# A change to a kernel

A Trainium2 kernel in raw Bass. Each change is traced through the code before it is run; then its result is given, and at the end why.

## The inputs

From the reference program:

~~~python
D_MODEL = 1024
BATCH = 1
SEQ = 1024
DEPTH = 1
MIX_WIDTH = D_MODEL
ATTN_WIDTH = MIX_WIDTH // 2
RET_WIDTH = MIX_WIDTH - ATTN_WIDTH
HEAD_DIM = 64
N_Q_HEADS = ATTN_WIDTH // HEAD_DIM
N_KV_HEADS = 2
GQA_GROUP = N_Q_HEADS // N_KV_HEADS
WINDOW = 128
BLOCK = 128
RET_HEADS = 4
RET_DK = RET_WIDTH // RET_HEADS
RET_DV = RET_WIDTH // RET_HEADS
CHUNK = 128
D_FF = 4 * D_MODEL
EPS = 1e-6
NEG_INF = -1e30
IN_SPLITS = (ATTN_WIDTH, N_KV_HEADS * HEAD_DIM, N_KV_HEADS * HEAD_DIM, RET_HEADS * RET_DK, RET_HEADS * RET_DK, RET_HEADS * RET_DV, RET_WIDTH)
IN_WIDTH = ATTN_WIDTH + 2 * N_KV_HEADS * HEAD_DIM + 2 * RET_HEADS * RET_DK + RET_HEADS * RET_DV + RET_WIDTH
kernel_name = 'hybrid_swa_sink_retention_adaln_block'
_drawn_inputs = setup_inputs
def setup_inputs(seed: int = 0) -> dict:
    key = jax.random.key(seed)
    ks = jax.random.split(key, 14)
    f32 = jnp.float32
    def normal(k, shape, scale):
        return jax.random.normal(k, shape, f32) * scale
    return {
        'x': normal(ks[0], (BATCH, SEQ, D_MODEL), 1.0),
        'c': normal(ks[1], (BATCH, D_MODEL), 1.0),
        'norm1_g': 1.0 + normal(ks[2], (DEPTH, D_MODEL), 0.05),
        'norm2_g': 1.0 + normal(ks[3], (DEPTH, D_MODEL), 0.05),
        'w_ada': normal(ks[4], (DEPTH, D_MODEL, 6 * D_MODEL), 0.5 * D_MODEL ** -0.5),
        'b_ada': normal(ks[5], (DEPTH, 6 * D_MODEL), 0.02),
        'w_in': normal(ks[6], (DEPTH, D_MODEL, IN_WIDTH), D_MODEL ** -0.5),
        'q_norm_g': 1.0 + normal(ks[7], (DEPTH, HEAD_DIM), 0.05),
        'k_norm_g': 1.0 + normal(ks[8], (DEPTH, HEAD_DIM), 0.05),
        'sinks': normal(ks[9], (DEPTH, N_Q_HEADS), 0.5),
        'ret_norm_g': 1.0 + normal(ks[10], (DEPTH, RET_WIDTH), 0.05),
        'w_out': normal(ks[11], (DEPTH, MIX_WIDTH, D_MODEL), MIX_WIDTH ** -0.5),
        'w_mlp1': normal(ks[12], (DEPTH, D_MODEL, D_FF), D_MODEL ** -0.5),
        'w_mlp2': normal(ks[13], (DEPTH, D_FF, D_MODEL), D_FF ** -0.5),
    }
def setup_inputs(seed=0):
    import zlib
    import numpy as np
    out = dict(_drawn_inputs(seed))
    spreads = {}
    factors = {'norm1_g': 3.787,
     'q_norm_g': 8.0,
     'k_norm_g': 8.0,
     'sinks': 200.0,
     'ret_norm_g': 7.364,
     'norm2_g': 8.0}
    for name, (base, spread) in spreads.items():
        noise = np.random.default_rng([zlib.crc32(name.encode()), seed]).standard_normal(out[name].shape)
        drawn = base * np.exp(spread * noise) if base else spread * noise
        out[name] = __import__('jax').numpy.asarray(drawn.astype(out[name].dtype))
    for name, factor in factors.items():
        out[name] = (out[name] * factor).astype(out[name].dtype)
    return out
~~~

## The kernel

This version passes the check below. Parts that the changes do not touch are left out, as marked.

~~~python
from contextlib import ExitStack
import concourse.bass as bass
from concourse import mybir
F32 = mybir.dt.float32
F32R = mybir.dt.float32r
ALU = mybir.AluOpType
ACT = mybir.ActivationFunctionType
AX_X = mybir.AxisListType.X
P = 128
D = 1024
S = 1024
KT = D // P
NB = S // P
HALF = 512
HEAD = 64
NQ, NKV = 8, 2
GQA = NQ // NKV
RH = 4
FF = 4 * D
EPS = 1e-6
IN_W = 2816
TK, TV, TQ, RQ, RK, RG, RV = 0, 1, 2, 6, 10, 14, 18
N_PROJ = IN_W // P
N_OUT = D // P
# ... lines 25 to 27 left out
T_A = N_PROJ
T_B = T_A + N_OUT
T_M = T_B + N_OUT
# ... lines 31 to 54 left out
def hybrid_layer(nc, x, c, norm1_g, norm2_g, w_ada, b_ada, w_in, q_norm_g, k_norm_g, sinks,
                 ret_norm_g, w_out, w_mlp1, w_mlp2, consts, x_spill, out):
    ctx = ExitStack()
    with ctx:
        KB = 1024
        BASE = 16512
        ACTS, REG, WTS, TMP = BASE, BASE + 64 * KB, BASE + 160 * KB, BASE + 184 * KB
# ... lines 62 to 66 left out
        proj = at("proj", [N_PROJ, S], REG + 8 * KB)
# ... lines 68 to 88 left out
        xin = at("xin", [XS, D], REG)
        xt = at("xt", [KT, S], REG + 44 * KB)
        acc = at("acc", [4 * D], REG + 80 * KB)
        wada1 = [at(f"wada1_{k}", [2 * D], off) for k, off in enumerate(
            [REG + (4 * XS + 8 * i) * KB for i in range(3)] + [REG + 88 * KB] + [ACTS + 8 * i * KB for i in range(4)])]
        wada2 = at("wada2", [2, D], REG)
        diag = at("diag", [NB, P], TMPB)
        sqj = at("sqj", [2, D], TMPB + 4 * KB)
# ... lines 97 to 110 left out
        wo_hi = at("wo_hi", [N_OUT, HK, P], REG + 32 * KB, F32R)
        wo_lo = at("wo_lo", [N_OUT, HK, P], REG + 48 * KB, F32R)
        sq2 = at("sq2", [2, HALF], REG + 80 * KB)
        sqa = at("sqa", [2, HALF], REG + 84 * KB)
        sd2 = at("sd2", [2, HALF], REG + 88 * KB)
        rinv2 = at("rinv2", [2, HALF], REG + 92 * KB)
        ht2 = at("ht2", [2, HALF], REG + 64 * KB)
        rel = at("rel", [S], TMPB)
        rsq = at("rsq", [S], TMPB + 4 * KB)
        fin = at("fin", [S], TMPB + 8 * KB)
        ost = [at("ost0", [NB, P], TMPB + 12 * KB), at("ost1", [NB, P], TMPB)]
        ps = ctx.enter_context(nc.psum_tensor("ps", [P, 8, HALF], F32))
        ident = cst[:, C_ID:C_ID + P]
        ones = cst[:, C_ONE:C_ONE + P]
        blk = cst[:, C_BLK:C_BLK + P]
        dist = cst[:, C_DIST:C_DIST + 2 * P]
        HALVES = [slice(0, HALF), slice(HALF, S)]
        def flat(ap):
            return ap.rearrange("p a b -> p (a b)")
        def bank_pair(slot):
            return flat(ps[:, 2 * slot:2 * slot + 2, :])
        def tile_of(tensor, m):
            return flat(tensor[:, bass.ds(m, 1), :])
        def tokens(n):
            return slice(n * P, (n + 1) * P)
        def sem(name):
            return ctx.enter_context(nc.semaphore(name))
        s_cst, s_vrow, s_sink = sem("consts_loaded"), sem("vectors_loaded"), sem("sinks_loaded")
        s_c, s_id = sem("c_loaded"), sem("identity_loaded")
        s_xin = [sem(f"x_loaded_{n}") for n in range(NB)]
        s_wada1 = [sem(f"w_ada1_loaded_{k}") for k in range(KT)]
        s_wada2 = [sem(f"w_ada2_loaded_{i}") for i in range(2)]
        s_raw = [sem("raw_loaded_0"), sem("raw_loaded_1")]
        s_spill, s_out = sem("x_spilled"), [sem("out_stored_0"), sem("out_stored_1")]
        s_last = sem("last_tile_stored")
        s_back = [sem(f"x_back_{m}") for m in range(KT)]
        s_whi, s_wlo = sem("w_hi_ready"), sem("w_lo_ready")
        s_mmp, s_mma, s_mmb, s_mmm = (sem(n) for n in ("proj_done", "out_a_done", "out_b_done", "mlp_done"))
        s_evp, s_eva, s_evb, s_evm = (sem(n) for n in ("proj_stored", "out_a_added", "out_b_added", "mlp_evacuated"))
        s_vt, s_ct = sem("vec_transposed"), sem("c_act_ready")
        s_xtp, s_xt, s_ssq, s_sd = sem("x_transposed"), sem("xt_ready"), sem("x_squares"), sem("x_sd")
        s_diag, s_hnp = sem("diag_ready"), sem("x_scaled_transposed")
        s_acc, s_adat, s_adar, s_ada = (sem("ada_partial_done"), sem("ada_turned"), sem("ada_banks_read"), sem("ada_ready"))
        s_hn, s_v1, s_hi1, s_act1, s_act1p = (sem("x_over_rms"), sem("modulated"), sem("modulated_hi"),
                                              sem("modulated_lo_by_vector"), sem("modulated_lo_by_pool"))
# ... lines 156 to 162 stand in the diff
        s_pt, s_pe, s_pv, s_ao = (sem("probs_transposed"), sem("probs_t_ready"), sem("attention_done"),
                                  sem("attention_stored"))
        s_ahi, s_amix = sem("attention_hi"), sem("attention_split")
        s_rt, s_rvn, s_kdn = sem("ret_kv_transposed"), sem("ret_v_natural"), sem("ret_k_natural")
        s_in, s_inn, s_qd = sem("inner_done"), sem("inner_decayed"), sem("q_decayed")
        s_o, s_kv, s_st = sem("ret_out_done"), sem("ret_kv_done"), sem("state_ready")
        s_var, s_rsd, s_nmr, s_on = sem("ret_var"), sem("ret_sd"), sem("ret_norm_terms"), sem("ret_normed")
        s_ot, s_rvl, s_rhi, s_rmix = sem("ret_transposed"), sem("ret_gated"), sem("ret_hi"), sem("ret_split")
        s_sq2, s_sqa, s_ss2, s_sd2 = sem("x1_squares"), sem("x1_squares_summed"), sem("x1_sums"), sem("x1_sd")
        s_h2, s_hi2, s_act2 = sem("normed2"), sem("normed2_hi"), sem("normed2_split")
        s_rsq, s_hih, s_hid = sem("relu_squared"), sem("hidden_hi"), sem("hidden_ready")
        s_half, s_ftr, s_ost = sem("last_half_done"), sem("final_transposed"), sem("out_staged")
        out_t = out[0].rearrange("(b p) n -> p b n", p=P)
        block = ctx.enter_context(nc.Block())
        def wait(eng, s, v):
            if not isinstance(v, int) or v > 0:
                eng.wait_ge(s, v)
        def wait_used(eng, t, mlp=False):
            if mlp or (isinstance(t, int) and t >= T_M):
                eng.wait_ge(s_mmm, t - (T_M - 1))
            elif t >= T_A:
                eng.wait_ge(s_mma, 3 if t == T_A else 2 * min(t - T_A + 1, N_OUT))
            elif t >= 0:
                eng.wait_ge(s_mmp, t + 1)
        def n_loads(t):
            return 2 if TQ <= t < TQ + GQA or T_A <= t < T_B else 1
        def loaded(t):
            return 16 * sum(n_loads(v) for v in range(t % 2, t + 1, 2))
        def k_tiles(t):
            return HK if isinstance(t, int) and T_A <= t < T_M else KT
        def pairs(eng, t0, n, step):
            assert t0 >= T_M and t0 + 2 * n < N_TILES
            with eng.Fori(0, n) as i:
                for s in range(2):
                    step(i * 2 + (t0 + s), s, i * 16 + loaded(t0 + s + 1))
        ACC1 = KT + 1
        NU = NB * NKV
        T_ATT = TQ + GQA
        ADA_OPS = 2
        ADA_TURN = {KT * (j + 1) // ADA_OPS + 1: j for j in range(4)}
        assert max(ADA_TURN) < RV and NU == N_PROJ - T_ATT
        OUT_A = [(0, 0), (1, 0), (0, 1), (1, 1)] + [(m, half) for m in range(2, N_OUT) for half in range(2)]
        NORM2_UNITS = {N_OUT + 2: 1, N_OUT + 3: 2, N_OUT + 4: 1, N_OUT + 5: 1, N_OUT + 6: 1, N_OUT + 7: 2}
        assert sum(NORM2_UNITS.values()) == KT
        @block.sync
        def _(sp):
            sp.dma_start(vrow[V_C:V_C + KT, :], c.rearrange("b (t p) -> (b t) p", p=P)).then_inc(s_c, 16)
            sp.dma_start(cst[:, 0:C_ONE], consts[:, 0:C_ONE]).then_inc(s_id, 16)
            for k in range(KT):
                for n in range(2 * k, min(2 * k + 2, NB)):
                    if n >= XS:
                        sp.wait_ge(s_hnp, n - XS + 1)
# ... lines 215 to 221 stand in the diff
            w_out_r = w_out[0][NQ * HEAD:, :].rearrange("(k p) n -> p k n", p=P)
            w1_k = w_mlp1[0].rearrange("(k p) n -> p k n", p=P)
            w2_k = w_mlp2[0].rearrange("(q k p) n -> p q k n", p=P, q=QUARTERS)
            def load(slot, src, ks=KT):
                sp.dma_start(w_raw[:, slot, 0:ks, :], src).then_inc(s_raw[slot], 16)
            for t in range(T_M):
                wait(sp, s_wlo, t - 1)
                if TQ <= t < TQ + GQA:
                    for g in range(NKV):
                        col = (t - TQ) * HEAD
                        sp.dma_start(w_raw[:, t % 2, :, g * HEAD:(g + 1) * HEAD],
                                     w_in_q[:, :, g, col:col + HEAD]).then_inc(s_raw[t % 2], 16)
                elif t < N_PROJ:
                    col = NQ * HEAD + t * P if t < TQ else (t + RH) * P if RG <= t < RV else (
                        t - RH) * P if t >= RV else t * P
                    load(t % 2, w_in_k[:, :, col:col + P])
                elif t < T_B:
                    for g in range(NKV):
                        sp.dma_start(w_raw[g * HEAD:(g + 1) * HEAD, t % 2, 0:HK, :],
                                     w_out_q[g][:, :, tokens(t - T_A)]).then_inc(s_raw[t % 2], 16)
                else:
                    load(t % 2, w_out_r[:, :, tokens(t - T_B)], HK)
                if t == 1:
                    sp.dma_start(cst[:, C_ONE:], consts[:, C_ONE:]).then_inc(s_cst, 16)
            for q in range(QUARTERS):
                for first, src in ((T_M + q * 2 * KT, w1_k[:, :, q * D:(q + 1) * D]),
                                   (T_M + (q * 2 + 1) * KT, w2_k[:, q, :, :])):
                    with sp.Fori(0, KT // 2) as i:
                        for s in range(2):
                            sp.wait_ge(s_wlo, i * 2 + (first + s - 1))
                            load(s, src[:, :, bass.ds(i * 2 * P + s * P, P)])
            for half in range(2):
                sp.wait_ge(s_ost, KT + half)
                blocks = slice(half * NB // 2, (half + 1) * NB // 2)
                sp.dma_start(out_t[:, blocks, tokens(KT - 1)], ost[1][:, blocks, :]).then_inc(s_last, 16)
            sp.wait_ge(s_last, 32)
        @block.gpsimd
        def _(pool):
# ... lines 260 to 277 left out
            def load_ada2(u):
# ... lines 279 to 281 left out
                pool.dma_start(wada2[:, u % 2, :],
                               w_ada[0, k * P:(k + 1) * P, (2 + j) * D:(3 + j) * D]).then_inc(s_wada2[u % 2], 16)
# ... lines 284 to 328 left out
        def _(pe):
# ... lines 330 to 333 left out
            def chain(bank, slot, hi, lo, cols, ks, koff=0, before=None, wh=w_hi, wl=w_lo):
                for k in range(ks):
                    if before is not None:
                        before(k)
                    mm = passes(bank, wh[:, slot, k, :], wl[:, slot, k, :], hi[:, koff + k, cols], lo[:, koff + k, cols],
                                k == 0, k == ks - 1)
                return mm
# ... lines 341 to 343 left out
            for n in range(NB + 1):
# ... lines 345 to 350 left out
                if n:
# ... lines 352 to 355 left out
                    for k in range(KT):
                        mm = pe.matmul(ps[:, 4 + 2 * ((n - 1) % 2) + k // 4, tokens(k % 4)],
                                       xin[:, (n - 1) % XS, tokens(k)], diag[:, n - 1, :], start=True, stop=True)
                    mm.then_inc(s_hnp, 1)
# ... lines 360 to 362 left out
            def ada_turn(j, bank):
                for m in range(KT):
                    tr = pe.transpose(ps[:, bank + m // 4, tokens(m % 4)],
                                      acc[:, j * D + m * P:j * D + (m + 1) * P], ident)
# ... lines 367 to 378 left out
            def turn_v():
                pe.wait_ge(s_evp, TV + 1)
                for n in range(NB):
                    tr = pe.transpose(ps[:, 6 + n // 4, (n % 4) * P:(n % 4 + 1) * P], proj[:, TV, tokens(n)], ident)
                tr.then_inc(s_vtr, 1)
            def scores(u):
# ... lines 385 to 390 left out
                for p in range(GQA):
                    mm = pe.matmul(ps[:, 4 + p // 2, (p % 2) * 256 + lo:(p % 2) * 256 + 256],
                                   proj[rows, TQ + p, tokens(n)],
                                   proj[rows, TK, (n - 1) * P + lo:(n + 1) * P], start=True, stop=True)
                mm.then_inc(s_sc, 1)
            def probs_turn(u):
# ... lines 397 to 399 left out
                pe.wait_ge(s_adar, 2 + sum(T_ATT + u + 1 >= t for t in ADA_TURN))
# ... lines 401 to 404 left out
            def attend(u):
# ... lines 406 to 409 left out
                for b in ((0, 1) if n else (1,)):
                    mm = pe.matmul(ps[g * HEAD:(g + 1) * HEAD, 6, :], vnat[:, n - 1 + b, g * HEAD:(g + 1) * HEAD],
                                   prt[:, b, :], start=(b == 0 or n == 0), stop=(b == 1))
                mm.then_inc(s_pv, 1)
# ... lines 414 to 427 left out
                    if t == 0:
                        unit_there(KT + k)
                    if (t, k) == (1, 7):
                        pe.wait_ge(s_cst, 16)
                        qk_sums(TK)
                chain(ps[:, 2 * t + 1, :], t, act_hi, act_lo, HALVES[1], KT, 0, before).then_inc(s_mmp, 1)
            for t in range(2, N_PROJ):
                slot, u = t % 2, t - T_ATT
                pe.wait_ge(s_wlo, t + 1)
                pe.wait_ge(s_evp, t - 1)
                for half in range(2):
                    def before(k):
                        if (half, k) == (0, 4) and t <= T_ATT and t - 1 != TV:
                            qk_sums(t - 1)
                        if (half, k) == (0, 5) and t == TV + 2:
                            turn_v()
                        if (half, k) == (0, 4) and t in ADA_TURN:
                            j = ADA_TURN[t]
                            pe.wait_ge(s_acc, ACC1 + KT * (j + 1))
                            pe.wait_ge(s_vn, 1)
                            wait(pe, s_ao, u - 1)
                            ada_turn(j, 6)
# ... lines 450 to 455 stand in the diff
                if u >= 0:
                    scores(u)
            def ret_in(n):
                wait(pe, s_kdn, n)
                wait(pe, s_rvn, n)
                for h in range(RH):
                    pe.transpose(ps[:, 2, tokens(h)], proj[:, RK + h, tokens(n)], ident)
                for h in range(RH):
                    tr = pe.transpose(ps[:, 3, tokens(h)], proj[:, RV + h, tokens(n)], ident)
                tr.then_inc(s_rt, 1)
                wait(pe, s_inn, n)
                if n == 0:
                    pe.wait_ge(s_add, NU)
                for h in range(RH):
                    mm = pe.matmul(ps[:, 4, tokens(h)], proj[:, RK + h, tokens(n)], proj[:, RQ + h, tokens(n)],
                                   start=True, stop=True)
                mm.then_inc(s_in, 1)
            def ret_out(n):
                pe.wait_ge(s_kdn, n + 1)
                pe.wait_ge(s_rvn, n + 1)
                wait(pe, s_st, n)
                if n + 1 < NB:
                    for h in range(RH):
                        mm = pe.matmul(ps[:, 6, tokens(h)], kdn[:, h, :], rvn[:, h, :], start=True, stop=True)
                    mm.then_inc(s_kv, 1)
# ... lines 481 to 483 left out
                for h in range(RH):
                    bank = ps[:, 5, tokens(h)]
                    mm = pe.matmul(bank, inn[:, h, :], rvn[:, h, :], start=True, stop=(n == 0))
                    if n:
                        mm = pe.matmul(bank, qd[:, h, :], st[n % 2][:, h, :], start=False, stop=True)
                mm.then_inc(s_o, 1)
# ... lines 490 to 495 left out
            for i, (m, half) in enumerate(OUT_A):
                if half == 0 or i < 4:
                    pe.wait_ge(s_wlo, T_A + m + 1)
                if i == 0:
                    pe.wait_ge(s_evp, N_PROJ - 1)
# ... lines 501 to 505 left out
                if i == 0:
                    pe.wait_ge(s_evp, N_PROJ)
# ... lines 508 to 514 left out
                    if n >= 2:
                        ret_turn(n - 2)
                    ret_out(n - 1)
                    if n < NB:
                        ret_in(n)
            def x1_sums(half):
                pe.wait_ge(s_sqa, (half + 1) * KT)
                wait(pe, s_sd2, half)
                pe.matmul(ps[:, 4, :], ones, sqa[:, half, :], start=True, stop=True).then_inc(s_ss2, 1)
            for b in range(2 * N_OUT):
                half, m = divmod(b, N_OUT)
                if half == 0:
                    pe.wait_ge(s_wlo, T_B + m + 1)
                if b < 2:
                    pe.wait_ge(s_eva, 2 * N_OUT - 1 + b)
                elif b < 4:
                    pe.wait_ge(s_kdn if b == 2 else s_rvn, NB)
                wait(pe, s_evb, b - 3)
                if b == 0:
                    pe.wait_ge(s_rmix, NB // 2)
                if b == N_OUT:
                    pe.wait_ge(s_rmix, NB)
                def before(k):
# ... lines 538 to 544 stand in the diff
                pe.wait_ge(s_evm, t - (T_M + 1))
                for half in range(2):
                    mm = chain(ps[:, 2 * slot + half, :], slot, hi, lo, HALVES[half], KT, 0,
                               (lambda k: before(half, k)) if before else None)
                mm.then_inc(s_mmm, 1)
            for half in range(2):
                for s in range(2):
                    def before(k):
                        if s == 0:
                            pe.wait_ge(s_act2, half * KT + k + 1)
                        if (half, s, k) == (0, 0, 5):
                            x1_sums(1)
                    if half == 0:
                        pe.wait_ge(s_wlo, T_M + s + 1)
                        if s == 0:
                            pe.wait_ge(s_evb, 2 * N_OUT - 3)
                    if (half, s) == (0, 1):
                        pe.wait_ge(s_evb, 2 * N_OUT)
                    mm = chain(ps[:, 2 * s + half, :], s, act_hi, act_lo, HALVES[half], KT, 0, before)
                    if half == 1:
                        mm.then_inc(s_mmm, 1)
            for q in range(QUARTERS):
                t0 = T_M + q * 2 * KT
# ... lines 568 to 602 left out
        def _(act):
# ... lines 604 to 611 left out
            def split_next(t):
                split_hi(t + 1, (t + 1) % 2, loaded(t + 1))
# ... lines 614 to 616 left out
            for n in range(NB + 1):
                if n < NB:
# ... lines 619 to 623 left out
                    act.activation(sd8[:, n:n + 1], ss[:, n:n + 1], ACT.Sqrt, bias=eps[:, :], scale=1.0 / D).then_inc(s_sd, 1)
# ... lines 625 to 631 left out
            split_next(-1)
            split_next(0)
# ... lines 634 to 637 left out
            def qk_sd(tile):
                i = 0 if tile == TK else tile - TQ + 1
                for half in range(2):
                    u = 2 * i + half
                    act.wait_ge(s_qss, u + 1)
                    wait(act, s_riq, u - 1)
                    act.activation(sdq[:, half, :], ps[:, 4 + half, :], ACT.Sqrt, bias=eps[:, :],
                                   scale=1.0 / HEAD).then_inc(s_sdq, 1)
            def exps(u):
                i, lo = u % 2, 0 if u >= NKV else P
                act.wait_ge(s_nm, u + 1)
                for p in range(GQA):
                    act.activation(pr[i][:, p, lo:], pr[i][:, p, lo:], ACT.Exp, bias=nm[:, i, p:p + 1],
                                   accum_out=den[:, i, p:p + 1])
                act.activation(ex[:, i, :], es[:, i, :], ACT.Exp).then_inc(s_exp, 1)
            def probs_copy(u):
                b0 = 0 if u >= NKV else 1
                act.wait_ge(s_pt, u + 1)
                wait(act, s_pv, u)
                act.activation(prt[:, b0:, :], ps[:, 6 + b0:8, :], ACT.Copy).then_inc(s_pe, 1)
            def attn_store(u):
                n, g = divmod(u, NKV)
                rows = slice(g * HEAD, (g + 1) * HEAD)
                act.wait_ge(s_pv, u + 1)
                act.activation(proj[rows, TQ:TQ + GQA, tokens(n)], ps[rows, 6, :].rearrange("p (k n) -> p k n", k=GQA),
                               ACT.Copy).then_inc(s_ao, 1)
            def attn_hi(half):
                for k in range(HK):
                    act.wait_ge(s_ao, (half + 1) * NU // 2)
                    act.activation(act_hi[:, k, HALVES[half]], proj[:, TQ + k, HALVES[half]], ACT.Copy).then_inc(s_ahi, 1)
            for t in range(N_PROJ):
# ... lines 669 to 678 stand in the diff
                if u >= 1:
                    probs_copy(u - 1)
                if t == 9:
# ... lines 682 to 690 stand in the diff
                    wait(act, s_qss, 2 * i)
                    act.wait_ge(s_evp, t + 1)
                    for half in range(2):
                        act.activation(sqb[:, half, :], proj[:, t, HALVES[half]], ACT.Square).then_inc(s_sqb, 1)
                if u >= 1:
                    attn_store(u - 1)
            exps(NU - 1)
            split_next(T_A)
            def ret_v(n):
                act.wait_ge(s_rt, n + 1)
                wait(act, s_o, n)
                act.activation(flat(rvn[:, :, :]), ps[:, 3, :], ACT.Copy).then_inc(s_rvn, 1)
            def ret_hi(n):
                act.wait_ge(s_rvl, n + 1)
                act.activation(act_hi[:, HK:, tokens(n)], rvl[:, :, :], ACT.Copy).then_inc(s_rhi, 1)
            def ret_norm(n):
                act.wait_ge(s_var, n + 1)
                act.activation(rsd[:, :], mv[:, :, 1], ACT.Sqrt, bias=eps[:, :]).then_inc(s_rsd, 1)
                act.wait_ge(s_nmr, n + 1)
                wait(act, s_ot, n)
                for h in range(RH):
                    on = act.activation(onr[:, h, :], ps[:, 5, tokens(h)], ACT.Identity,
                                        bias=nmr[:, h:h + 1], scale=rri[:, h:h + 1])
                on.then_inc(s_on, 1)
            ret_v(0)
            probs_copy(NU - 1)
# ... lines 717 to 723 stand in the diff
                if n < NB:
                    ret_v(n)
                if n == N_OUT - 1:
                    act.wait_ge(s_in, NB)
# ... lines 728 to 733 stand in the diff
                act.activation(sd2[:, half, :], ps[:, 4, :], ACT.Sqrt, bias=eps[:, :], scale=1.0 / D).then_inc(s_sd2, 1)
            def norm2_hi():
                half, k = divmod(unit[0], KT)
                act.wait_ge(s_h2, unit[0] + 1)
                act.activation(act_hi[:, k, HALVES[half]], ht2[:, unit[0] % 2, :], ACT.Identity,
                               bias=ada[:, 3 * KT + k:3 * KT + k + 1]).then_inc(s_hi2, 1)
                unit[0] += 1
            for b in range(2 * N_OUT):
# ... lines 742 to 748 stand in the diff
                act.activation(sq2[:, b % 2, :], x1t[:, m, HALVES[half]], ACT.Square).then_inc(s_sq2, 1)
                if b == N_OUT + 1:
                    norm2_sd(0)
                for _ in range(NORM2_UNITS.get(b, 0)):
                    norm2_hi()
            norm2_sd(1)
            for _ in range(KT):
                norm2_hi()
            def up(q):
                t0 = T_M + q * 2 * KT
                def step(t, slot, count):
                    split_hi(t + 1, 1 - slot, count, mlp=True)
                    relu_split(t, slot, t - t0, q)
                return step
            def relu_split(t, slot, m, q):
                act.wait_ge(s_mmm, t - (T_M - 1))
                wait(act, s_rsq, m + q * KT)
                act.activation(rel[:, :], bank_pair(slot), ACT.Relu).then_inc(s_evm, 1)
                act.wait_ge(s_rsq, m + (q * KT + 1))
                act.activation(tile_of(hid_hi, m), rsq[:, :], ACT.Copy).then_inc(s_hih, 1)
            def down(t, slot, count):
                split_hi(t + 1, 1 - slot, count, mlp=True)
# ... lines 771 to 798 left out
        def _(dve):
# ... lines 800 to 812 left out
                dve.tensor_tensor(w_lo[:, slot, 0:ks, :], w_raw[:, slot, 0:ks, :], w_hi[:, slot, 0:ks, :].bitcast(F32),
                                  ALU.subtract).then_inc(s_wlo, 1)
            def split_next(t):
                split_lo(t + 1, (t + 1) % 2)
            link(dve.memset(eps[:, :], EPS))
            def ada_step(j, k, row, s_row, u):
                dve.wait_ge(s_row, u)
                if k == 0:
                    dve.tensor_scalar(j, row, ct[:, 0:1], None, ALU.mult).then_inc(s_acc, 1)
                else:
                    dve.scalar_tensor_tensor(out=j, in0=row, scalar=ct[:, k:k + 1], in1=j,
                                             op0=ALU.mult, op1=ALU.add).then_inc(s_acc, 1)
            def rms_diag(n):
                dve.wait_ge(s_sd, n + 1)
                link(dve.reciprocal(rs8[:, n:n + 1], sd8[:, n:n + 1]))
                dve.tensor_scalar(diag[:, n, :], ident, rs8[:, n:n + 1], None, ALU.mult).then_inc(s_diag, 1)
            dve.wait_ge(s_id, 16)
            dve.wait_ge(s_ct, 1)
            for k in range(KT):
                for n in range(2 * k, min(2 * k + 2, NB)):
                    rms_diag(n)
                wait(dve, s_acc, k)
                if k < KT - 1:
# ... lines 836 to 842 stand in the diff
                    link(dve.tensor_scalar(qg8[:, :], vec[:, V_QG:V_QG + 1], HEAD ** -0.5, None, ALU.mult))
                    dve.wait_ge(s_sink, 16)
                    link(dve.tensor_scalar(nsink[:, :], sink[:, :], -1.0, None, ALU.mult))
            def ada_vector(j, bank, turned):
                dst = ada[:, j * KT:(j + 1) * KT]
                dve.wait_ge(s_adat, turned)
                dve.tensor_reduce(dst, ps[:, bank:bank + 2, :].rearrange("p b (m r) -> p (b m) r", r=P), AX_X,
                                  ALU.add).then_inc(s_adar, 1)
                dve.wait_ge(s_adar, turned)
                bias = vec[:, V_BADA + j * KT:V_BADA + (j + 1) * KT]
                if j in (1, 4):
                    gain, a = (V_N1, a1) if j == 1 else (V_N2, a2)
                    link(dve.scalar_tensor_tensor(out=dst, in0=dst, scalar=1.0, in1=bias, op0=ALU.add, op1=ALU.add))
                    link(dve.tensor_tensor(a[:, :], dst, vec[:, gain:gain + KT], ALU.mult))
                else:
                    link(dve.tensor_tensor(dst, dst, bias, ALU.add))
            ada_vector(1, 2, 1)
            ada_vector(0, 0, 2)
            def low1(u):
                half, k = divmod(u, KT)
                if u % 4 == 3:
                    return
                dve.wait_ge(s_hi1, u + 1)
# ... lines 866 to 875 left out
            def qk_norm(tile):
                i = 0 if tile == TK else tile - TQ + 1
                gain = vec[:, V_KG:V_KG + 1] if tile == TK else qg8[:, 0:1]
                for half in range(2):
                    u = 2 * i + half
                    dve.wait_ge(s_sdq, u + 1)
                    wait(dve, s_qn, u - 1)
                    dve.reciprocal(riq[:, half, :], sdq[:, half, :]).then_inc(s_riq, 1)
                    dve.wait_ge(s_riq, u + 1)
                    dve.scalar_tensor_tensor(out=proj[:, tile, HALVES[half]], in0=proj[:, tile, HALVES[half]], scalar=gain,
                                             in1=riq[:, half, :], op0=ALU.mult, op1=ALU.mult).then_inc(s_qn, 1)
# ... lines 887 to 899 left out
                                              op0=ALU.mult, op1=ALU.min))
                dve.tensor_tensor(es[:, i, :], nm[:, i, :], sink[:, heads], ALU.add).then_inc(s_nm, 1)
            def normalise(u):
                i, lo = u % 2, 0 if u >= NKV else P
                dve.wait_ge(s_exp, u + 1)
                link(dve.tensor_tensor(den[:, i, :], den[:, i, :], ex[:, i, :], ALU.add))
                link(dve.reciprocal(rd[:, i, :], den[:, i, :]))
                for p in range(GQA):
                    pn = dve.tensor_scalar(pr[i][:, p, lo:], pr[i][:, p, lo:], rd[:, i, p:p + 1], None, ALU.mult)
                pn.then_inc(s_pn, 1)
            def attn_lo(half):
                for k in range(HK):
                    dve.wait_ge(s_ahi, half * HK + k + 1)
                    dve.tensor_tensor(act_lo[:, k, HALVES[half]], proj[:, TQ + k, HALVES[half]],
                                      act_hi[:, k, HALVES[half]].bitcast(F32), ALU.subtract).then_inc(s_amix, 1)
            def ada_step2(a):
                j, k = divmod(a, KT)
                dve.wait_ge(s_acc, ACC1 + a)
                ada_step(acc[:, j * D:(j + 1) * D], k, wada2[:, a % 2, :], s_wada2[a % 2], 16 * (a // 2 + 1))
            for t in range(N_PROJ):
                u = t - T_ATT
                a = ADA_OPS * (t - 1)
                if 0 <= a < 4 * KT:
# ... lines 923 to 938 stand in the diff
                dve.wait_ge(s_rt, n + 1)
                wait(dve, s_o, n)
                kdec = cst[:, C_KDEC:C_KDEC + RH].unsqueeze(2).broadcast_to([P, RH, P])
                dve.tensor_tensor(kdn[:, :, :], ps[:, 2, :].rearrange("p (h n) -> p h n", h=RH), kdec,
                                  ALU.mult).then_inc(s_kdn, 1)
            def ret_inner(n):
                dve.wait_ge(s_in, n + 1)
                dve.tensor_tensor(flat(inn[:, :, :]), ps[:, 4, :], cst[:, C_DEC:C_DEC + RH * P],
                                  ALU.mult).then_inc(s_inn, 1)
            def ret_state(n):
                dve.wait_ge(s_kv, n + 1)
                wait(dve, s_o, n)
                new, old = st[(n + 1) % 2], st[n % 2]
                if n == 0:
                    dve.tensor_copy(flat(new[:, :, :]), ps[:, 6, :]).then_inc(s_st, 1)
                    return
                dve.wait_ge(s_st, n)
                for h in range(RH):
                    sn = dve.scalar_tensor_tensor(out=new[:, h, :], in0=old[:, h, :],
                                                  scalar=cst[:, C_CHUNK + h:C_CHUNK + h + 1],
                                                  in1=ps[:, 6, tokens(h)], op0=ALU.mult, op1=ALU.add)
                sn.then_inc(s_st, 1)
            def ret_stats(n):
# ... lines 962 to 966 left out
                for h in range(RH):
                    b = dve.bn_aggr(mv[:, h, :], bn[:, h, :])
                b.then_inc(s_var, 1)
            def ret_terms(n):
                dve.wait_ge(s_rsd, n + 1)
                dve.wait_ge(s_var, n + 1)
                link(dve.reciprocal(rri[:, :], rsd[:, :]))
                dve.scalar_tensor_tensor(out=nmr[:, :], in0=mv[:, :, 0], scalar=-1.0, in1=rri[:, :],
                                         op0=ALU.mult, op1=ALU.mult).then_inc(s_nmr, 1)
            def ret_gate(n):
                dve.wait_ge(s_ot, n + 1)
                wait(dve, s_rmix, n)
                dve.tensor_tensor(rvl[:, :, :], ps[:, 7, :].rearrange("p (h n) -> p h n", h=RH),
                                  proj[:, RG:RG + RH, tokens(n)], ALU.mult).then_inc(s_rvl, 1)
            def ret_lo(n):
                dve.wait_ge(s_rhi, n + 1)
                dve.tensor_tensor(act_lo[:, HK:, tokens(n)], rvl[:, :, :], act_hi[:, HK:, tokens(n)].bitcast(F32),
                                  ALU.subtract).then_inc(s_rmix, 1)
            def add_a(i):
                m, half = OUT_A[i]
                if half == 0:
                    dve.wait_ge(s_back[m], 16)
                dve.wait_ge(s_mma, i + 1)
# ... lines 990 to 996 stand in the diff
            ret_k(0)
            add_a(1)
            dve.wait_ge(s_pt, NU)
# ... lines 1000 to 1006 stand in the diff
                if n < NB:
                    ret_state(n - 1)
                ret_stats(n - 1)
                if n < NB:
                    ret_k(n)
                ret_terms(n - 1)
                if n < NB:
                    ret_inner(n)
                if n >= 2:
                    ret_lo(n - 2)
                if n == 1:
                    dve.wait_ge(s_evp, RG + RH)
                    for h in range(RH):
# ... lines 1020 to 1025 stand in the diff
                    split_next(T_A + n)
                if n < NB:
                    add_a(2 * n + 1)
            unit = [0]
            def norm2_lo(u):
                half, k = divmod(u, KT)
                dve.wait_ge(s_hi2, u + 1)
                dve.scalar_tensor_tensor(out=act_lo[:, k, HALVES[half]], in0=ht2[:, u % 2, :],
                                         scalar=ada[:, 3 * KT + k:3 * KT + k + 1],
                                         in1=act_hi[:, k, HALVES[half]].bitcast(F32), op0=ALU.add,
                                         op1=ALU.subtract).then_inc(s_act2, 1)
            def norm2_unit():
                u = unit[0]
                half, k = divmod(u, KT)
                if k == 0:
                    dve.wait_ge(s_sd2, half + 1)
                    link(dve.reciprocal(rinv2[:, half, :], sd2[:, half, :]))
                wait(dve, s_act2, u - 1)
                dve.scalar_tensor_tensor(out=ht2[:, u % 2, :], in0=x1t[:, k, HALVES[half]], scalar=a2[:, k:k + 1],
                                         in1=rinv2[:, half, :], op0=ALU.mult, op1=ALU.mult).then_inc(s_h2, 1)
                if k:
                    norm2_lo(u - 1)
                unit[0] += 1
            for b in range(2 * N_OUT):
                half, m = divmod(b, N_OUT)
                if b <= N_OUT:
                    split_next(T_B + b)
                dve.wait_ge(s_mmb, b + 1)
# ... lines 1054 to 1060 stand in the diff
                    norm2_unit()
            norm2_lo(KT - 1)
            for _ in range(KT):
                norm2_unit()
            norm2_lo(2 * KT - 1)
            def square_split(t, m, q):
                dve.wait_ge(s_evm, t - (T_M - 1))
                wait(dve, s_hid, m + q * KT)
                dve.tensor_tensor(rsq[:, :], rel[:, :], rel[:, :], ALU.mult).then_inc(s_rsq, 1)
                dve.wait_ge(s_hih, m + (q * KT + 1))
                dve.tensor_tensor(tile_of(hid_lo, m), rsq[:, :], tile_of(hid_hi, m).bitcast(F32),
                                  ALU.subtract).then_inc(s_hid, 1)
            def up(q):
                t0 = T_M + q * 2 * KT
                def step(t, slot, count):
                    split_lo(t + 1, 1 - slot)
                    square_split(t, t - t0, q)
                return step
            def down(q):
                t1 = T_M + (q * 2 + 1) * KT
                def step(t, slot, count):
                    if not isinstance(t, int) or t + 1 < N_TILES:
                        split_lo(t + 1, 1 - slot)
# ... lines 1084 to 1112 left out
_INS = ["x", "c", "norm1_g", "norm2_g", "w_ada", "b_ada", "w_in", "q_norm_g", "k_norm_g", "sinks", "ret_norm_g",
        "w_out", "w_mlp1", "w_mlp2"]
def kernel(**inputs):
# ... lines 1116 to 1127 left out
    args.append(nc.dram_tensor("out_0_dram", (1, S, D), F32, kind="ExternalOutput").ap())
# ... lines 1129 to 1131 left out
~~~

## The check

Each version is built for the chip and then run in the instruction-level simulator with its race detector on. The run must end, and the outputs must be finite and agree with the reference within bounds. A version can fail by a data race, a semaphore race, a deadlock, NaN or inf, wrong values, a read of memory that it has not written, or a refusal by the build. The simulator fills memory that was never written with NaN and refuses most reads of bytes that still belong to an earlier tile. The race detector takes semaphore waits and drains, with what follows from them, as order. Queue order serves between TensorE's matmuls and transposes, except in the row-tile case below; on another engine it does not order a compute instruction's write after an earlier compute instruction's read, whatever the distance. It also counts as data races, when nothing orders them, two engines on one PSUM bank and 32-partition quadrant, reads included; two matmuls from different row tiles of one tiling mode into one bank and quadrant; and two Pool instructions in which different Q7 cores both read or both write the same 16 partitions, the cores being counted from each operand's start partition. A wait on an engine's compute instruction covers its earlier compute instructions. Most reads of SBUF or PSUM bytes last written under another tensor's name are refused, padding included.

## Change 1, to the kernel above

~~~diff
--- before.py
+++ after.py
@@ -156,7 +156,7 @@
         s_dve = sem("vector_step")
         s_sqb, s_qss, s_sdq, s_riq, s_qn = (sem("qk_squares"), sem("qk_sums"), sem("qk_sd"), sem("qk_rms_inverse"),
                                             sem("qk_normed"))
-        s_gate = sem("ret_gate_ready")
+        s_gate, s_last0 = sem("ret_gate_ready"), sem("last_proj_first_half_done")
         s_vtr, s_vn = sem("v_transposed"), sem("v_natural")
         s_sc, s_add, s_nm, s_exp, s_pn = (sem("scores_done"), sem("scores_biased"), sem("neg_max_ready"),
                                           sem("exp_done"), sem("probs_ready"))
@@ -215,7 +215,11 @@
                         sp.wait_ge(s_xtp, n - XS + 1)
                         sp.wait_ge(s_ssq, n - XS + 1)
                     sp.dma_start(xin[:, n % XS, :], x[0, n * P:(n + 1) * P, :]).then_inc(s_xin[n], 16)
-                sp.dma_start(wada1[k][:, :], w_ada[0, k * P:(k + 1) * P, 0:2 * D]).then_inc(s_wada1[k], 16)
+                if k < KT - 1:
+                    sp.dma_start(wada1[k][:, :], w_ada[0, k * P:(k + 1) * P, 0:2 * D]).then_inc(s_wada1[k], 16)
+            for j in (1, 0):
+                sp.dma_start(wada1[KT - 1][:, j * D:(j + 1) * D],
+                             w_ada[0, (KT - 1) * P:KT * P, j * D:(j + 1) * D]).then_inc(s_wada1[KT - 1], 16)
             w_in_k = w_in[0].rearrange("(k p) n -> p k n", p=P)
             w_in_q = w_in[0][:, 0:NQ * HEAD].rearrange("(k p) (g n) -> p k g n", p=P, g=NKV)
             w_out_q = w_out[0][0:NQ * HEAD, :].rearrange("(g k d) n -> g d k n", g=NKV, k=GQA)
@@ -450,6 +454,8 @@
                         if (half, k) == (1, 4) and u >= 1:
                             probs_turn(u - 1)
                     mm = chain(ps[:, 2 * slot + half, :], slot, act_hi, act_lo, HALVES[half], KT, 0, before)
+                    if (t, half) == (N_PROJ - 1, 0):
+                        mm.then_inc(s_last0, 1)
                 mm.then_inc(s_mmp, 1)
                 if u >= 1:
                     attend(u - 1)
@@ -538,7 +544,7 @@
                     if (b, k) == (N_OUT + 1, 1):
                         x1_sums(0)
                 chain(ps[:, b % 4, :], m, act_hi, act_lo, HALVES[half], HK, HK, before, wo_hi, wo_lo).then_inc(s_mmb, 1)
-                if b == 1:
+                if b == 2:
                     ret_turn(NB - 1)
             def product(t, slot, hi, lo, before=None):
                 pe.wait_ge(s_wlo, t + 1)
@@ -669,10 +675,10 @@
                 u = t - T_ATT
                 if u >= 1:
                     exps(u - 1)
+                if 0 < t <= T_ATT and t - 1 != TV:
+                    qk_sd(t - 1)
                 if t:
                     split_next(t)
-                if 0 < t <= T_ATT and t - 1 != TV:
-                    qk_sd(t - 1)
                 if t == TV + 2:
                     act.wait_ge(s_vtr, 1)
                     act.activation(flat(vnat[:, :, :]), flat(ps[:, 6:8, :]), ACT.Copy).then_inc(s_vn, 1)
@@ -682,9 +688,10 @@
                     act.wait_ge(s_spill, 16 * KT)
                 if t == RV:
                     act.wait_ge(s_adat, 6)
+                if t == N_PROJ - 1:
+                    act.wait_ge(s_last0, 1)
+                    attn_hi(0)
                 act.wait_ge(s_mmp, t + 1)
-                if t == N_PROJ - 1:
-                    attn_hi(0)
                 act.activation(proj[:, t, :], bank_pair(t % 2), ACT.Silu if RG <= t < RV else ACT.Copy).then_inc(s_evp, 1)
                 if t < T_ATT and t != TV:
                     i = 0 if t == TK else t - TQ + 1
@@ -717,7 +724,7 @@
             attn_store(NU - 1)
             attn_hi(1)
             for n in range(1, NB + 1):
-                if n < N_OUT - 1:
+                if 1 < n < N_OUT - 1:
                     split_next(T_A + n)
                 if n >= 2:
                     ret_hi(n - 2)
@@ -728,6 +735,8 @@
                     act.wait_ge(s_qd, NB)
                     split_next(T_A + n)
                 ret_norm(n - 1)
+                if n == 1:
+                    split_next(T_A + n)
             unit = [0]
             def norm2_sd(half):
                 act.wait_ge(s_ss2, half + 1)
@@ -742,7 +751,7 @@
                 half, m = divmod(b, N_OUT)
                 if b <= N_OUT:
                     split_next(T_B + b)
-                if b == 1:
+                if b == 2:
                     ret_hi(NB - 1)
                 act.wait_ge(s_evb, b + 1)
                 wait(act, s_sqa, b - 1)
@@ -836,7 +845,7 @@
                     ada_step(acc[:, 0:2 * D], k, wada1[k][:, :], s_wada1[k], 16)
                 else:
                     ada_step(acc[:, D:2 * D], k, wada1[k][:, D:2 * D], s_wada1[k], 16)
-                    ada_step(acc[:, 0:D], k, wada1[k][:, 0:D], s_wada1[k], 16)
+                    ada_step(acc[:, 0:D], k, wada1[k][:, 0:D], s_wada1[k], 32)
                 if k == KT - 3:
                     dve.wait_ge(s_vt, 2)
                     link(dve.tensor_copy(vec[:, :], ps[:, 7, 0:V_ROWS]))
@@ -923,16 +932,18 @@
                     ada_step2(a)
                 if u >= 1:
                     normalise(u - 1)
+                if 0 < t <= T_ATT and t - 1 != TV:
+                    qk_norm(t - 1)
                 if t:
                     dve.wait_ge(s_wlo, 2)
                     split_next(t)
-                if 0 < t <= T_ATT and t - 1 != TV:
-                    qk_norm(t - 1)
                 if t in ADA_TURN:
                     j = 2 + ADA_TURN[t]
                     ada_vector(j, 6, j + 1)
                 if 0 <= a < 4 * KT:
                     ada_step2(a + 1)
+                if t == N_PROJ - 1:
+                    attn_lo(0)
                 if u >= 0:
                     bias_max(u)
             def ret_k(n):
@@ -990,7 +1001,6 @@
                 dve.scalar_tensor_tensor(out=x1t[:, m, HALVES[half]], in0=ps[:, i % 2, :],
                                          scalar=ada[:, 2 * KT + m:2 * KT + m + 1], in1=x1t[:, m, HALVES[half]],
                                          op0=ALU.mult, op1=ALU.add).then_inc(s_eva, 1)
-            attn_lo(0)
             normalise(NU - 1)
             split_next(T_A)
             add_a(0)
@@ -1000,7 +1010,7 @@
             ret_inner(0)
             attn_lo(1)
             for n in range(1, NB + 1):
-                if n < N_OUT - 1:
+                if 1 < n < N_OUT - 1:
                     split_next(T_A + n)
                 if n >= 2:
                     ret_gate(n - 2)
@@ -1020,6 +1030,7 @@
                         dve.tensor_scalar(proj[:, RG + h, :], proj[:, RG + h, :], vec[:, V_RET + h:V_RET + h + 1],
                                           None, ALU.mult).then_inc(s_gate, 1)
                     dve.wait_ge(s_gate, RH)
+                    split_next(T_A + n)
                 if n < NB:
                     add_a(2 * n)
                 if n == N_OUT - 1:
@@ -1054,7 +1065,7 @@
                 dve.scalar_tensor_tensor(out=x1t[:, m, HALVES[half]], in0=ps[:, b % 4, :],
                                          scalar=ada[:, 2 * KT + m:2 * KT + m + 1], in1=x1t[:, m, HALVES[half]],
                                          op0=ALU.mult, op1=ALU.add).then_inc(s_evb, 1)
-                if b == 1:
+                if b == 2:
                     ret_gate(NB - 1)
                     ret_lo(NB - 1)
                 for _ in range(NORM2_UNITS.get(b, 0)):
~~~

### Trace

1. The hunks in order.
   - `s_last0` is a new semaphore.
   - Sync splits the last `wada1[7]` load into two DMAs, j=1 then j=0, both on `s_wada1[7]`.
   - PE increments `s_last0` after the first half of tile 21.
   - PE moves `ret_turn(NB - 1)` from b=1 to b=2.
   - ACT puts `qk_sd` before `split_next(t)`.
   - ACT moves `attn_hi(0)` ahead of `s_mmp >= 22`, behind `s_last0 >= 1`.
   - ACT moves the n=1 split behind `ret_norm(0)`, and `ret_hi(7)` to b=2.
   - DVE waits 32 instead of 16 for the j=0 part of `wada1[7]`.
   - DVE swaps `qk_norm` and `split_next`, and moves `attn_lo(0)` into t=21.
   - DVE moves the n=1 split after the gate products, and `ret_gate(7)`/`ret_lo(7)` to b=2.

2. The split load. For k=0..6 one DMA of [128, 2048] goes out on `s_wada1[k]`, and DVE waits 16, which is its full count. For k=7 sync issues `wada1[KT - 1][:, j * D:(j + 1) * D]` for j=1, then j=0. Each is [128, 1024] with `.then_inc(s_wada1[KT - 1], 16)`. No wait stands between them. The bytes are disjoint: columns 1024..2047, then 0..1023. Source and destination shapes agree, and together they cover what the single load covered.

3. Who reads it. At k=7 the else branch runs `ada_step(acc[:, D:2 * D], k, wada1[k][:, D:2 * D], s_wada1[k], 16)`, and `ada_step` does `dve.wait_ge(s_row, u)` with u=16. Next comes `wada1[k][:, 0:D]` with u=32. The final total is 32, so there is no starvation, and the second wait covers both parts.

4. Does 16 mean that the j=1 part has landed? Both DMAs can be in flight at once. The Trainium skill's DMA page states that a DMA's engines finish independently, each posting its own +1, that completion is not FIFO per issuing engine, and that two DMAs in flight sharing one semaphore can let a wait pass before the first has landed. With 128 partitions k=16 engines serve each DMA. For example, 15 engines may have finished j=1 while one engine has also posted for j=0, so the count is 16 with one engine's share of j=1 missing. The wait at 16 can therefore be met by increments of either DMA. DVE might then read columns 1024..2047 of stale partitions.

5. Could an outside wait separate them? The j=0 issue follows j=1 directly in sync's stream. DVE's `s_wada1[7] >= 16` is the only printed wait on that value, and nothing on sync waits for it. Printed two-DMA users behave otherwise. For query tiles `n_loads(t)` is 2 and `loaded(t)` counts both. Before tile t+2 reuses the slot, sync waits on `s_wlo >= t + 1`, which follows the use of tile t. `s_last` is waited on at 32 after both stores. Neither has a partial threshold with two DMAs open. The suspicion stands.

6. `attn_hi(0)` early. It writes `act_hi[:, 0:4, 0:512]`. The last projection readers of those columns are tile 21's half 0, whose final matmul increments `s_last0`. Half 1 reads columns 512..1023. `attn_hi(0)` also waits `s_ao >= 8`, and by t=21 the stores through u=13 have been issued, 14 increments. On PE `mm` is reassigned in half 1, so `s_mmp` still receives its own increment. `probs_copy(14)` precedes on ACT and waits for a turn issued within half 1, reachable without `attn_hi`. No cycle.

7. `attn_lo(0)` in t=21 waits `s_ahi` 1..4, which ACT gives after `s_last0`, so the old `act_lo` first-half reads are done too. `bias_max(15)` follows and waits on scores issued after half 1, and PE does not need `attn_lo` for that. `s_amix` still counts half 0 and then half 1. Closed.

8. The query/key swap. At t=1, `qk_sd(0)` needs the sums PE issues at `(t, k) == (1, 7)`. Tile 1's weights were split before the loop on ACT, and `split_next(0)` belongs to iteration 0 or earlier. At t=3, PE's `qk_sums(2)` sits in tile 3, whose split was made in iteration 2 on both engines. ACT gives `s_sdq` before its split of tile 4, and DVE takes it in the same order. At t=6 it is the same with tile 5. No printed wait makes the sums depend on the next tile's split.

9. The n=1 split of tile T_A+2. On ACT it now follows `ret_norm(0)`, needing `s_var` and `s_nmr`. DVE makes `ret_stats(0)` and `ret_terms(0)` before its own split at n=1. PE needs that weight at i=4, where m=2. The lines placing `ret_out(0)` among the first i are left out, so its position is not settled. DVE's `add_a(2)` follows the split, and the split's use wait is `s_mma >= 3`, met by chain i=2, which the adds already made allow on the printed bank rule i % 2.

10. The move to b=2. PE's b=3 needs no `s_evb` (b-3 is 0), and b=4 needs 1. DVE adds b=2 after `s_mmb >= 3`, then gates and waits `s_rhi`. ACT runs `ret_hi(7)` at b=2 before waiting `s_evb >= 3`. The DVE add comes before the gate, so there is no cycle. `s_rmix >= 8` is asked at b=8, later. ACT's square at b=1 now precedes `ret_hi(7)`. Whether `sq2` slot 1 at REG+82 KiB touches the retention buffers rests on left-out address lines.

11. Weighing. Step 4 is early in the kernel, in the modulation phase, and holds on every schedule as an ambiguous threshold: 16 of a possible 32 from two unordered DMAs. A stale read of `wada1[7]` is its consequence, but the semaphore is the root and its wait is what a race detector would name first. Later moves close on printed lines or rest on hidden ones. The forecast is a semaphore race on `s_wada1[7]`, with a data race as the second reading.

Verdict before the run: it fails with a semaphore race (chance of passing: 6 in 100).

### Result

The version failed with a semaphore race.

~~~text
SemaphoreRace: DVE (I-5833) waits for semaphore $120 w_ada1_loaded_7 >= 16, which can be met by SP (I-157) (incremented it to 16) and also by SP (I-158) (incremented it to 32): on hardware the wait may pass after either.
~~~

## Trying a fix

Step 4 found it: DVE (I-5833) is the wait for 16 on `w_ada1_loaded_7`, SP (I-157) the j=1 load and SP (I-158) the j=0 load. The repair must count the two loads apart; a second semaphore keeps both in flight and keeps the split.

~~~diff
--- before.py
+++ after.py
@@ -140,4 +140,5 @@
         s_xin = [sem(f"x_loaded_{n}") for n in range(NB)]
         s_wada1 = [sem(f"w_ada1_loaded_{k}") for k in range(KT)]
+        s_wada1_j0 = sem("w_ada1_last_j0_loaded")
         s_wada2 = [sem(f"w_ada2_loaded_{i}") for i in range(2)]
         s_raw = [sem("raw_loaded_0"), sem("raw_loaded_1")]
@@ -220,5 +221,5 @@
             for j in (1, 0):
                 sp.dma_start(wada1[KT - 1][:, j * D:(j + 1) * D],
-                             w_ada[0, (KT - 1) * P:KT * P, j * D:(j + 1) * D]).then_inc(s_wada1[KT - 1], 16)
+                             w_ada[0, (KT - 1) * P:KT * P, j * D:(j + 1) * D]).then_inc(s_wada1[KT - 1] if j else s_wada1_j0, 16)
             w_in_k = w_in[0].rearrange("(k p) n -> p k n", p=P)
             w_in_q = w_in[0][:, 0:NQ * HEAD].rearrange("(k p) (g n) -> p k g n", p=P, g=NKV)
@@ -846,5 +847,5 @@
                 else:
                     ada_step(acc[:, D:2 * D], k, wada1[k][:, D:2 * D], s_wada1[k], 16)
-                    ada_step(acc[:, 0:D], k, wada1[k][:, 0:D], s_wada1[k], 32)
+                    ada_step(acc[:, 0:D], k, wada1[k][:, 0:D], s_wada1_j0, 16)
                 if k == KT - 3:
                     dve.wait_ge(s_vt, 2)
~~~

Each semaphore now receives one load's 16, so each DVE wait names one DMA and the full count proves its columns landed. The repair takes one more semaphore. The larger risk is a second fault in the moved retention or weight-split steps, whose addresses and PE positions are partly left out. Steps 6 to 8 hold, and passing is likely. Chance of passing: 83 in 100.

The patched version passed the check.

The run confirms that counting the two loads apart closes the race, and the moved steps in the same version passed with it; none was tested alone, and the patched version was not run on a chip. The patch cures the fault: each wait now counts one load. No order is added between the loads, and the split is kept, at the price of one semaphore. Counting the loads apart was not the only possible repair, as the try's "must" suggests. Waiting for 32 before either part is read would also remove the race, but the first part could then not be used while the second is in flight; ordering the j=0 issue after the j=1 load's full count would remove it too, but the two loads could then not be in flight together.

## Why change 1 failed

The message reports that the wait for 16 can be met by either load. An increment that such a wait does not count is safe when it is ordered after the wait, or after the increments that the wait counts. The j=0 load's increment is ordered after neither. The physical ground is the Trainium skill's DMA page, cited in step 4. Before the change one DMA loaded the whole row block and alone incremented `s_wada1[7]`, so both waits for 16 asked for its full count. A chip could be harmed too: the same page reports stale partitions on trn2 when two DMAs in flight share a semaphore. This kernel on a chip is not run.

The trace in hindsight. The forecast was right. Steps 3 to 5 decided it and hold, as does step 6's count of 14 attention stores before `attn_hi(0)`.

Step 9 left the placing of `ret_out(0)` open and used a bank rule inferred from the adds. Step 10 left the `sq2` overlap to unprinted address lines. The failing run stopped at the semaphore and says nothing of them. The patched version keeps those moves and passed, which settles both doubts for the simulator only. The data race kept as a second reading in step 11 is a consequence of the same shared count, and the patched version does not have it.

To carry over. When one DMA is split in two so that a consumer can start on the first part, check whether both parts increment one semaphore with nothing that orders the second part's increment after the consumer's wait or after the first part's full count. A wait at the first 16 then does not show that the first part has landed, even though the final total is right.
